# A change to a kernel

A Trainium2 kernel in Tile for eight cores. Each change is traced through the code before it is run; then its result is given, and at the end why.

## The inputs

From the reference program:

~~~python
D_MODEL = 1024
BATCH = 1
SEQ = 1024
DEPTH = 1
SB_HEAD_DIM = 64
SB_WIDTH = D_MODEL // 4
SB_HEADS = SB_WIDTH // SB_HEAD_DIM
SB_BLOCK = 128
DN_HEAD_DIM = 128
DN_WIDTH = D_MODEL // 2
DN_HEADS = DN_WIDTH // DN_HEAD_DIM
DN_CONV = 4
DN_CHUNK = 64
HG_VAL_DIM = 64
HG_KEY_DIM = 64
HG_WIDTH = D_MODEL // 4
HG_HEADS = HG_WIDTH // HG_VAL_DIM
HG_KEY_WIDTH = HG_HEADS * HG_KEY_DIM
HG_CHUNK = 16
D_MIX = SB_WIDTH + DN_WIDTH + HG_WIDTH
SPLIT_SIZES = (SB_WIDTH, SB_WIDTH, SB_WIDTH,
               3 * DN_WIDTH, DN_WIDTH, DN_HEADS, DN_HEADS,
               HG_KEY_WIDTH, HG_KEY_WIDTH, HG_WIDTH, HG_WIDTH)
D_IN_PROJ = sum(SPLIT_SIZES)
D_FF = -(-8 * D_MODEL // (3 * 256)) * 256
EPS = 1e-6
kernel_name = "hybrid_sb_gdn_hgrn2_trunk"
_drawn_inputs = setup_float32
def setup_float32(seed: int = 0) -> dict:
    key = jax.random.key(0)
    ks = jax.random.split(key, 20)
    f32 = jnp.float32
    def gain(k, shape):
        return 1.0 + 0.02 * jax.random.normal(k, shape, f32)
    dt = jnp.exp(jax.random.uniform(ks[6], (DEPTH, DN_HEADS), f32, math.log(1e-3), math.log(1e-1)))
    return {
        "x": jax.random.normal(ks[0], (BATCH, SEQ, D_MODEL), f32),
        "norm1": gain(ks[1], (DEPTH, D_MODEL)),
        "w_in": jax.random.normal(ks[2], (DEPTH, D_MODEL, D_IN_PROJ), f32) * D_MODEL ** -0.5,
        "sb_gain": gain(ks[3], (DEPTH, SB_HEAD_DIM)),
        "dn_conv": jax.random.normal(ks[4], (DEPTH, DN_CONV, 3 * DN_WIDTH), f32) * DN_CONV ** -0.5,
        "dn_a_log": jnp.log(jax.random.uniform(ks[5], (DEPTH, DN_HEADS), f32, 1.0, 16.0)),
        "dn_dt_bias": dt + jnp.log(-jnp.expm1(-dt)),
        "dn_gain": gain(ks[7], (DEPTH, DN_HEAD_DIM)),
        "hg_lb_logits": 0.1 * jax.random.normal(ks[8], (DEPTH, HG_KEY_WIDTH), f32),
        "hg_gain": gain(ks[9], (DEPTH, HG_VAL_DIM)),
        "w_out": jax.random.normal(ks[10], (DEPTH, D_MIX, D_MODEL), f32) * D_MIX ** -0.5,
        "norm2": gain(ks[11], (DEPTH, D_MODEL)),
        "w_gate": jax.random.normal(ks[12], (DEPTH, D_MODEL, D_FF), f32) * D_MODEL ** -0.5,
        "w_up": jax.random.normal(ks[13], (DEPTH, D_MODEL, D_FF), f32) * D_MODEL ** -0.5,
        "w_down": jax.random.normal(ks[14], (DEPTH, D_FF, D_MODEL), f32) * D_FF ** -0.5,
        "final_norm": gain(ks[15], (D_MODEL,)),
    }
def setup_float32(seed=0):
    import zlib
    import numpy as np
    out = dict(_drawn_inputs(seed))
    spreads = {}
    factors = {'norm1': 3.024,
     'sb_gain': 5.097,
     'dn_gain': 7.365,
     'hg_gain': 8.0,
     'norm2': 4.456,
     'final_norm': 2.861}
    for name, (base, spread) in spreads.items():
        noise = np.random.default_rng([zlib.crc32(name.encode()), seed]).standard_normal(out[name].shape)
        drawn = base * np.exp(spread * noise) if base else spread * noise
        out[name] = __import__('jax').numpy.asarray(drawn.astype(out[name].dtype))
    for name, factor in factors.items():
        out[name] = (out[name] * factor).astype(out[name].dtype)
    return out
def setup_inputs():
    return {k: jnp.asarray(v).astype(jnp.bfloat16) for k, v in setup_float32(0).items()}
~~~

## The kernel

This version passes the check below. Parts that the changes do not touch are left out, as marked.

~~~python
import numpy as np
import ml_dtypes
import concourse.bass as bass
from concourse import mybir
from concourse.kernels.custom_comms.mesh import (
    tile_mesh_alltoall_device,
)
from concourse.libnrt import CoreAddress, get_dma_mask_from_physical, logical_to_physical_core_id
F32 = mybir.dt.float32
BF = mybir.dt.bfloat16
AF = mybir.ActivationFunctionType
OP = mybir.AluOpType
AX = mybir.AxisListType
EPS = 1e-6
LE = "natural_log_exp_and_others"
# ... lines 16 to 21 stand in the diff
    return {}
def _tables():
    i = np.arange(128)
    t = {}
    t["ident"] = np.eye(128)
    t["tri"] = (i[:, None] <= i[None, :]).astype(np.float64)
    t["negm"] = np.where(i[None, :] >= i[:, None], 0.0, -1e30)
    lm = []
    for s in LEVELS:
        m = np.zeros((128, 128))
# ... lines 32 to 35 left out
    t["lmask"] = np.concatenate(lm, 1)
    t["sbm"] = np.where(i[None, :] < i[:, None], 0.0, -1e30)
    a = np.arange(32)
    ps = i % 32
    hm = []
    for s in LOW:
        if s == 0:
            hm.append((ps[:, None] == a[None, :]).astype(np.float64))
        else:
            hm.append(((ps[:, None] // (2 * s) == a[None, :] // (2 * s)) & ((ps[:, None] // s) % 2 == 0)
                       & ((a[None, :] // s) % 2 == 1)).astype(np.float64))
    t["hmask"] = np.concatenate(hm, 1)
    t["bmask"] = (i[:, None] // 32 == i[None, :] // 32).astype(np.float64)
    return t
def kernel(tc, ins, outs):
    nc = tc.nc
    V, S, G, T, SP = nc.vector, nc.scalar, nc.gpsimd, nc.tensor, nc.sync
    act = S.activation
    tabs = _tables()
    x, w_in, out = ins["x"], ins["w_in"], outs[0]
    pid = nc.partition_id()
    spid = SP.partition_id()
    from contextlib import ExitStack
    st = ExitStack()
    with st:
        pers = st.enter_context(tc.sbuf_pool(name="pers", bufs=1))
        def P(shape, dt, name, pool=pers):
            return pool.tile(shape, dt, name=name)
        def banks(ps, two):
            def pp(dt=F32):
                return ps.tile([128, 512 if dt == F32 else 1024], dt, name="pp", tag="pp", bufs=4)
            def pq(dt=F32):
                n = 1024 if two else 512
# ... lines 69 to 86 stand in the diff
        V.memset(one1[:], 1.0)
        S.preload_act_table_set(LE)
        n12 = P([16, 128], BF, "n12")
        w_out_t = P([128, 8, 1024], BF, "w_out_t")
# ... lines 91 to 99 left out
        ab = ExitStack()
        phAB = ab.enter_context(tc.sbuf_pool(name="phAB", bufs=1))
        hT = P([128, 8, 1024], BF, "hT", phAB)
        w6 = P([128, 8, 384], BF, "w6", phAB)
        wab = P([128, 8, 2], BF, "wab", phAB)
        cvr = P([12, 128], BF, "cvr", phAB)
        scal = P([128, 2], BF, "scal", phAB)
        wz = P([128, 8, 768], BF, "wz", phAB)
        hTo = P([128, 8, 128], BF, "hTo", phAB)
        x_all = P([128, 8, 1024], BF, "x_all", phAB)
# ... lines 110 to 117 stand in the diff
        def ldw(j):
            off = SP.snap(A[j] + 64 * r4 + sel * (B[j] - A[j]) + 64 * selr)
            SP.dma_start(out=w6[:, :, 64 * j:64 * (j + 1)], in_=win_v[:, :, bass.ds(off, 64)])
# ... lines 121 to 144 stand in the diff
        SP.dma_start(out=gains[:, 64:128], in_=ins["hg_gain"][0:1, :].broadcast_to([128, 64]))
        SP.dma_start(out=gains[:, 128:256], in_=ins["dn_gain"][0:1, :].broadcast_to([128, 128]))
        SP.dma_start(out=x_own[:], in_=x[0, bass.ds(spid * 128, 128), :])
        wo = ins["w_out"][0]
        SP.dma_start(out=w_out_t[0:64, 0:4, :], in_=wo[0:256, :].rearrange("(h p) c -> p h c", p=64))
        SP.dma_start(out=w_out_t[64:128, 0:4, :], in_=wo[768:1024, :].rearrange("(h p) c -> p h c", p=64))
        SP.dma_start(out=w_out_t[:, 4:8, :], in_=wo[256:768, :].rearrange("(h p) c -> p h c", p=128))
        wgv = ins["w_gate"][0].rearrange("(k p) c -> p k c", p=128)
        wuv = ins["w_up"][0].rearrange("(k p) c -> p k c", p=128)
        for c in range(3):
            cs = slice(512 * c, 512 * c + 512)
            SP.dma_start(out=wg_t[:, :, cs], in_=wgv[:, :, cs])
            SP.dma_start(out=wu_t[:, :, cs], in_=wuv[:, :, cs])
# ... lines 158 to 161 left out
        ab.close()
        tile_mesh_alltoall_device(tc, recv[:], send[:], replica_groups=GROUP)
        with tc.psum_pool(name="psC", bufs=1) as psum, tc.manual_schedule(engines=ENG):
            _post(nc, tc, dict(locals()))
def norm_scale(E, ss, rstd, n_el):
# ... lines 167 to 175 stand in the diff
    T.transpose(pt[:, 0:16], E["n12"][:, :], ident[0:16, 0:16])
    V.tensor_copy(n12c[:], pt[:, 0:16])
# ... lines 178 to 184 stand in the diff
        G.tensor_tensor(sl, sl, bc(64), OP.mult)
    ssp = [pool.tile([128, 2], F32, name="ss", tag="ss", bufs=4) for _ in range(4)]
    ss = [ssp[n // 2][:, n % 2:n % 2 + 1] for n in range(8)]
# ... lines 188 to 248 stand in the diff
    G.tensor_tensor(E["hTo"][:], E["hT"][:, :, bass.ds(gpid * 128, 128)],
                    E["n1c"].unsqueeze(2).broadcast_to([128, 8, 128]), OP.mult)
def _gate_parts(nc, E, dn):
    V, T, G, S = nc.vector, nc.tensor, nc.gpsimd, nc.scalar
    act, pq, hTo, wz, gmul, gains = E["act"], E["pq"], E["hTo"], E["wz"], E["gmul"], E["gains"]
    ez = E["apool"].tile([128, 768], F32, name="ez", tag="ez")
    G.tensor_copy(gmul[:, 0:4, 0:64], gains[:, 0:64].unsqueeze(1).broadcast_to([128, 4, 64]))
    st = {}
    def mm(k):
        if k == 0:
            if dn:
                st["z"], st["g"] = pq()[:], pq()[:]
            else:
                t = pq()
# ... lines 263 to 265 left out
    def acts(i=None):
        if i in (None, 0):
            act(ez[:, 0:512], st["z"], AF.Exp, scale=-1.0)
            st["zs"] = E["apool"].tile([128, 512], F32, name="zs", tag="sgk" if dn else "f512", bufs=2 if dn else 3)
            act(st["zs"][:], st["z"], AF.Copy)
        if i in (None, 1):
            act(ez[:, 512:768], st["g"][:, 0:256], AF.Exp, scale=-1.0)
        if i in (None, 2):
            act(ez[:], ez[:], AF.Ln, bias=1.0)
        if i in (None, 3):
            act(ez[:], ez[:], AF.Exp, scale=-1.0)
    def fin():
        G.tensor_tensor(ez[:, 0:512], st["zs"][:], ez[:, 0:512], OP.mult)
        G.tensor_tensor(gmul[:, 0:4, 64:128], ez[:, 512:768].rearrange("p (h c) -> p h c", h=4),
# ... lines 280 to 284 left out
def _post(nc, tc, E):
    V, S, G, T, SP = nc.vector, nc.scalar, nc.gpsimd, nc.tensor, nc.sync
    act, ident, ins = E["act"], E["ident"], E["ins"]
    pp, pq = E["banks"](E["psum"], False)
    recv, gmul, w_out_t, x_own, n2c = E["recv"], E["gmul"], E["w_out_t"], E["x_own"], E["n2c"]
    wg_t, wu_t, P = E["wg_t"], E["wu_t"], E["P"]
# ... lines 291 to 296 left out
    for c in range(0, 1280, 512):
        cs, gs = slice(c, min(1280, c + 512)), slice(1536 + c, min(2816, 2048 + c))
        SP.dma_start(out=wg2[:, :, cs], in_=E["wgv"][:, :, gs])
        SP.dma_start(out=wu2[:, :, cs], in_=E["wuv"][:, :, gs])
# ... lines 301 to 303 left out
        SP.dma_start(out=wd_t[:, j:j2, :], in_=wdv[:, j:j2, :])
    SP.dma_start(out=fin_g[:], in_=ins["final_norm"].rearrange("(a c) -> a c", a=1).broadcast_to([128, 1024]))
# ... lines 306 to 326 left out
    def spin(n):
        for _ in range(n):
            T.matmul(warm[:], ident[:], w_out_t[:, 0, 0:512], start=True, stop=True)
    for kh in range(2):
        for hf in range(2):
            cs = slice(512 * hf, 512 * hf + 512)
# ... lines 333 to 336 left out
    for hf in range(2):
        cs = slice(512 * hf, 512 * hf + 512)
# ... lines 339 to 344 left out
    for hf in range(2):
        cs = slice(512 * hf, 512 * hf + 512)
        V.tensor_tensor(x1[:, cs], pso[hf][:], x_own[:, cs], OP.add)
    for hf in range(2):
        cs = slice(512 * hf, 512 * hf + 512)
# ... lines 350 to 386 left out
    for hf in range(2):
        cs = slice(512 * hf, 512 * hf + 512)
# ... lines 389 to 400 left out
    with tc.collective(replica_groups=GROUP, shared_outs=[every[:]], sems=7) as cc:
        for arm in tc.SwitchCoreId([ET.Pool, ET.SP, ET.Activation]):
# ... lines 403 to 408 left out
            else:
                SP.dma_start(out=ov[:, 0, :], in_=fin[:])
                cc.wait_entry_barrier(synchronizes=[every[:]])
                for r in range(1, 8):
                    n = bin(get_dma_mask_from_physical(phys[r], phys[0])).count("1")
                    cc.wait_inc(cc.sems[r - 1], n, acquire=[every[:, r, :]])
                    (SP if r % 2 == 0 else S).dma_start(out=ov[:, r, :], in_=every[:, r, :])
def _sb_hg(nc, tc, E):
    V, S, G, T = nc.vector, nc.scalar, nc.gpsimd, nc.tensor
    act = S.activation
    hT, w6, ident, identf = E["hT"], E["w6"], E["ident"], E["identf"]
    sbm, hmask, bmask, eps = E["sbm"], E["hmask"], E["bmask"], E["eps"]
    send, wz = E["send"], E["wz"]
    with (tc.sbuf_pool(name="shp", bufs=1) as pool, tc.psum_pool(name="ps_shp", bufs=1) as psum,
          tc.manual_schedule(engines=ENG)):
        pp, pq = E["pp"], E["pq"] = E["banks"](psum, True)
        def P(shape, dt, name):
            return pool.tile(shape, dt, name=name)
        f512 = lambda nm: pool.tile([128, 512], F32, name=nm, tag="f512", bufs=3)
# ... lines 428 to 434 left out
        early = {}
        def kk_mm(half, k):
            if k == 0:
                early["kk"] = pp()
# ... lines 439 to 448 stand in the diff
        def zsig(i):
            hh = i // 4
            L = 128 * (i + 1)
            r = slice(64 * hh, 64 * hh + 64)
            z = pq()
            qs = sbq[r, 128 * (i % 4):128 * (i % 4) + 128]
            for c0 in range(0, L, 512):
                c1 = min(L, c0 + 512)
                T.matmul(z[:, c0:c1], qs, kk[r, c0:c1], start=True, stop=False, skip_group_check=True)
            T.matmul(z[:, L - 128:L], ident[:], sbm, start=False, stop=True, skip_group_check=True)
            kps[i] = P([128, L], F32, "kp%d" % i)
            act(kps[i][:], z[:, 0:L], AF.Sigmoid, scale=-0.125)
        wts = {}
        def scan(i):
            L = 128 * (i + 1)
            Pt = pool.tile([128, 1026], F32, name="Pt", tag="Pt", bufs=2)
            G.memset(Pt[:, L:L + 1], 1.0)
            V.tensor_tensor_scan(Pt[:, 0:L][:, ::-1], kps[i][:][:, ::-1], zer[:].broadcast_to([128, L]), 1.0,
                                 OP.mult, OP.add)
            wts[i] = pool.tile([128, 1024], BF, name="wt", tag="hh", bufs=2)
            G.tensor_tensor(wts[i][:, 0:L], Pt[:, 1:L + 1], Pt[:, 0:L], OP.subtract)
        def tr(i, eng=None):
            L = 128 * (i + 1)
            pw = pp(BF)
            for j in range(i + 1):
                T.transpose(pw[:, 128 * j:128 * j + 128], wts[i][:, 128 * j:128 * j + 128], ident[:])
            wT = pool.tile([128, 1024], BF, name="wT", tag="wT", bufs=2)
            if eng is V:
                V.tensor_copy(wT[:, 0:L], pw[:, 0:L])
            else:
                act(wT[:, 0:L], pw[:, 0:L], AF.Copy)
            wts[i] = wT
# ... lines 481 to 484 left out
        def proj(slot):
            ps = pp()
            for k in range(8):
                for hh in range(2):
                    T.matmul(ps[64 * hh:64 * hh + 64, :], w6[:, k, 64 * slot:64 * slot + 64],
# ... lines 490 to 496 stand in the diff
        zsig(3)
        kk_ev(1)
        scan(3)
        zsig(7)
        scan(7)
        hf_ps = proj(2)
        kk_ = P([128, 512], BF, "kk_")
        act(kk_[:], hf_ps[:], AF.Sigmoid, scale=-1.0)
        zsig(6)
        hq_ps = proj(3)
# ... lines 507 to 511 left out
        S.preload_act_table_set(LE)
# ... lines 513 to 516 left out
        act(t1[:], t1[:], AF.Exp, scale=-1.0)
        act(t1[:], t1[:], AF.Ln, bias=1.0)
# ... lines 519 to 522 left out
        V.scalar_tensor_tensor(logf[:], hf_ps[:], 0.0, t1[:], OP.min, OP.subtract)
        b = P([128, 512], F32, "b")
        for c in range(4):
            cs = slice(128 * c, 128 * c + 128)
            V.tensor_tensor_scan(b[:, cs], logf[:, cs], zer[:].broadcast_to([128, 128]), 0.0, OP.add, OP.add)
# ... lines 528 to 536 left out
        bc = b[:].rearrange("p (c t) -> p c t", t=128)
# ... lines 538 to 567 left out
        gmm, gacts, gfin, gfin2 = _gate_parts(nc, E, False)
# ... lines 569 to 599 left out
        qdec = P([128, 512], BF, "qdec")
        G.tensor_tensor(qdec[:], qq[:], e[:], OP.mult)
        kvp = pp()
        for hh in range(2):
# ... lines 604 to 615 left out
        for hh in range(2):
# ... lines 617 to 661 left out
        for hh in range(2):
# ... lines 663 to 690 left out
        spin = lambda n: [T.matmul(warm[:], ident[:], wz[:, 0, 0:512], start=True, stop=True) for _ in range(n)]
        ops_ = pp()
        for n in range(8):
            c, hh = n % 4, n // 4
            T.matmul(ops_[:, 64 * n:64 * n + 64], ST[:, n, :], VI[:, n, 64:128], start=True, stop=False)
            T.matmul(ops_[:, 64 * n:64 * n + 64], qdec[:, 128 * c:128 * c + 128], Sbf[:, n, :], start=False, stop=True)
        spin(6)
# ... lines 698 to 703 left out
        def red(u):
            V.tensor_reduce(ssx[:, 8 * u:8 * u + 8], sqs[u][:].rearrange("p (n c) -> p n c", n=8), axis=AX.X, op=OP.add)
            norm_scale(E, ssx[:, 8 * u:8 * u + 8], ssx[:, 8 * u:8 * u + 8], 64)
        def put(u):
            V.tensor_tensor(send[:, :, 64 * u:64 * u + 64], srcs[u].rearrange("p (n c) -> p n c", n=8),
                            ssx[:, 8 * u:8 * u + 8].unsqueeze(2).broadcast_to([128, 8, 64]), OP.mult)
# ... lines 710 to 714 left out
def _dn(nc, tc, E):
    V, S, G, T = nc.vector, nc.scalar, nc.gpsimd, nc.tensor
    act = S.activation
    hT, w6, wab, cvr, scal = E["hT"], E["w6"], E["wab"], E["cvr"], E["scal"]
    ident, tri, negm, lmask, eps, one1 = (E[k] for k in ("ident", "tri", "negm", "lmask", "eps", "one1"))
    send, wz = E["send"], E["wz"]
    with (tc.sbuf_pool(name="dnp", bufs=1) as pool, tc.psum_pool(name="ps_dnp", bufs=1) as psum,
          tc.manual_schedule(engines=ENG)):
        pp, pq = E["pp"], E["pq"] = E["banks"](psum, False)
        def P(shape, dt, name, tag=None):
            return pool.tile(shape, dt, name=name, tag=tag or name)
        E["apool"] = pool
# ... lines 727 to 733 stand in the diff
                T.matmul(ps[:], w6[:, k, 128 * slot[j]:128 * slot[j] + 128], hT[:, k, 512 * half:512 * half + 512],
                         start=k == 0, stop=k == 7)
                if k % step == step - 1 and k < 7:
                    yield
            dst = pre[j][:, 3 + 512 * half:3 + 512 * half + 512]
            if eng is V:
# ... lines 740 to 762 stand in the diff
        xa = P([128, 8], F32, "xa")
# ... lines 764 to 890 stand in the diff
        brk = P([128, 8], F32, "brk")
        V.tensor_tensor(brk[:], beta[:], rk[:], OP.mult)
# ... lines 893 to 899 stand in the diff
            pv4 = lambda t, h: t[g][:].rearrange("p (b h s) -> p b h s", h=2, s=s)[:, :, h, :]
            q1 = pp()
            for c in range(4):
                n = 4 * g + c
                T.matmul(q1[:, 64 * c:64 * c + 64].rearrange("p (b s) -> p b s", s=s), N[:, n, :], v1(X, n, 0),
                         start=True, stop=True)
            msk = lmask[:, 64 * li:64 * li + 64]
            if s == 64:
                V.tensor_tensor(v4(Q, 0), q1[:, 0:256].rearrange("p (n s) -> p n s", n=4),
                                msk.unsqueeze(1).broadcast_to([128, 4, 64]), OP.mult)
            else:
                V.tensor_tensor(Q[:, 4 * g:4 * g + 4, :].rearrange("p n (b h s) -> p n b h s", h=2, s=s)[:, :, :, 0, :],
                                q1[:, 0:256].rearrange("p (n b s) -> p n b s", n=4, s=s),
                                msk.rearrange("p (b s) -> p b s", s=s).unsqueeze(1).broadcast_to([128, 4, 64 // s, s]),
                                OP.mult)
            yield
            if li < 6:
                for n in range(4 * g, 4 * g + 4):
                    T.matmul(pv(XP, n, 0), Y[:, n, :], v1(Q, n, 0), start=False, stop=False, skip_group_check=True)
                act(v4(X, 0), pv4(XP, 0), AF.Copy)
            for n in range(4 * g, 4 * g + 4):
                T.matmul(pv(YP, n, 1), Q[:, n, :], v1(Y, n, 1), start=False, stop=False, skip_group_check=True)
            if g == 1:
                act(v4(Y, 1), pv4(YP, 1), AF.Copy)
            else:
                V.tensor_copy(v4(Y, 1), pv4(YP, 1))
        Vt = P([128, 8, 128], BF, "Vt")
        def convv(g):
            ps = pp()
# ... lines 929 to 935 stand in the diff
            act(Vt[:, 4 * g:4 * g + 4, :], ps[:].rearrange("p (n c) -> p n c", n=4), AF.Silu)
            yield
        VK = P([128, 8, 256], BF, "VK")
        KA = P([128, 8, 256], BF, "KA")
        b8 = lambda a: a.unsqueeze(2).broadcast_to([128, 8, 128])
        ktm = P([128, 8, 128], BF, "ktm")
        def ktok():
            ptk = pp(BF)
            for n in range(8):
                T.transpose(ptk[:, 128 * n:128 * n + 128], sil[:, 1, 128 * n:128 * n + 128], ident[:])
            return ptk
        def ktok2(ptk):
# ... lines 948 to 957 stand in the diff
                n = 4 * g + c
                T.matmul(ps2[:, 128 * c:128 * c + 128], sil[:, 1, 128 * n:128 * n + 128], sil[:, 0, 128 * n:128 * n + 128],
                         start=True, stop=True)
            return ps2
        def attd(g, ps2, c):
            n = 4 * g + c
# ... lines 964 to 1011 stand in the diff
        gmm, gacts, gfin, gfin2 = _gate_parts(nc, E, True)
        for li in range(7):
            lg = [level(li, g) for g in range(2)]
            next(lg[0])
            next(lg[1])
# ... lines 1017 to 1024 stand in the diff
        RT = P([128, 8, 128], BF, "RT", "pre1")
        def uw(n):
            ps = pp()
            T.matmul(ps[:, 0:256], Y[:, n, :], VK[:, n, :], start=True, stop=True)
            act(UW[:, n, :], ps[:, 0:256], AF.Copy, scale=brk[:, n:n + 1])
        def prt(n):
            ps = pp()
            T.matmul(ps[:, 0:256], UW[:, n, 128:256], KA[:, n, :], start=True, stop=True)
            V.tensor_copy(PT[:, n, :], ps[:, 0:128])
            V.tensor_tensor(RT[:, n, :], ps[:, 128:256], qdec[:, n, :], OP.add)
        for n in range(10):
            if n < 8:
# ... lines 1037 to 1044 stand in the diff
        OPS = [pq(), pq()]
        warm = pp()
        spin = lambda n: [T.matmul(warm[:], ident[:], wz[:, 0, 0:512], start=True, stop=True) for _ in range(n)]
        sso = P([128, 8], F32, "sso")
        jk = P([128, 128], BF, "jk")
        ssq = P([128, 8], F32, "ssq")
        V.tensor_scalar(ssq[:], sst[:, 0:8], 128.0 * EPS, None, OP.mult)
        def onorm(lo, hi):
            V.scalar_tensor_tensor(sso[:, lo:hi], sso[:, lo:hi], 1.0 / 128, ssq[:, lo:hi], OP.mult, OP.add)
            act(sso[:, lo:hi], sso[:, lo:hi], AF.Ln)
            act(sso[:, lo:hi], sso[:, lo:hi], AF.Exp, scale=-0.5)
        for n in range(8):
            o = OPS[n % 2][:, 128 * (n // 2):128 * (n // 2) + 128]
            if n < 7:
                ps = pp()
                T.matmul(ps[:, 0:128], KA[:, n, 0:128], UW[:, n, 0:128], start=True, stop=n == 0)
                if n > 0:
                    T.matmul(ps[:, 0:128], PT[:, n, :], Sb[:, n, :], start=False, stop=True)
                    V.scalar_tensor_tensor(Sb[:, n + 1, :], Sf[(n + 1) % 2][:], cd[:, n:n + 1], ps[:, 0:128], OP.mult, OP.add)
                    if n < 6:
                        V.scalar_tensor_tensor(Sf[n % 2][:], Sf[(n + 1) % 2][:], cd[:, n:n + 1], ps[:, 0:128], OP.mult, OP.add)
                else:
                    V.tensor_copy(Sb[:, 1, :], ps[:, 0:128])
                    V.tensor_copy(Sf[0][:], ps[:, 0:128])
# ... lines 1069 to 1082 stand in the diff
                onorm(0, 7)
        for u, lo, hi in ((0, 0, 4), (1, 0, 3), (1, 3, 4)):
            if hi == 4 and u == 1:
                onorm(7, 8)
            V.tensor_tensor(send[:, 2 * lo + u:2 * hi - 1 + u:2, :],
                            OPS[u][:, 128 * lo:128 * hi].rearrange("p (n c) -> p n c", c=128),
                            sso[:, 2 * lo + u:2 * hi - 1 + u:2].unsqueeze(2).broadcast_to([128, hi - lo, 128]), OP.mult)
        gfin2()
~~~

## The check

Each version is built for the chip and then run in the instruction-level simulator with its race detector on. The run must end, and the outputs must be finite and agree with the reference within bounds. A version can fail by a data race, a semaphore race, a deadlock, NaN or inf, wrong values, a read of memory that it has not written, or a refusal by the build. The simulator fills memory that was never written with NaN and refuses most reads of bytes that still belong to an earlier tile. Tile gives a tile its slot at its first write; tiles of one tag take their slots in the order in which the code first writes them, while other ready work may be reordered; a deadlock over slots is found when the kernel is built.

## Change 1, to the kernel above

~~~diff
--- before.py
+++ after.py
@@ -16,6 +16,7 @@
 GROUP = [list(range(8))]
 ET = mybir.EngineType
 ENG = {ET.Activation, ET.DVE, ET.PE, ET.Pool}
+NQ = 4
 LEVELS = (1, 2, 4, 8, 16, 32, 64)
 LOW = (16, 8, 4, 2, 1, 0)
 def input_shard_spec():
@@ -69,18 +70,18 @@
                 return ps.tile([128, n if dt == F32 else 2 * n], dt, name="pq", tag="pq", bufs=2 if two else 4)
             return pp, pq
         ident = P([128, 128], BF, "ident")
-        cst_f = P([128, 128 * 2 + 64], F32, "cst_f")
-        cst_b = P([128, 448 + 128 + 192 + 128], BF, "cst_b")
-        f_np = np.concatenate([tabs["tri"], tabs["negm"], tabs["ident"][:, 0:64]], 1).astype(np.float32)
-        b_np = np.concatenate([tabs["lmask"], tabs["sbm"], tabs["hmask"], tabs["bmask"]], 1).astype(ml_dtypes.bfloat16)
+        cst_f = P([128, 64], F32, "cst_f")
+        cst_b = P([128, 448 + 128 * 4 + 192], BF, "cst_b")
+        b_np = np.concatenate([tabs[k] for k in ("tri", "negm", "lmask", "sbm", "hmask", "bmask")], 1)
         d_id = nc.inline_tensor(tabs["ident"].astype(ml_dtypes.bfloat16), name="c_id")
-        d_f = nc.inline_tensor(f_np, name="c_f")
-        d_b = nc.inline_tensor(b_np, name="c_b")
-        tri, negm, identf = cst_f[:, 0:128], cst_f[:, 128:256], cst_f[0:64, 256:320]
-        lmask = cst_b[:, 0:448]
-        sbm = cst_b[:, 448:576]
-        hmask = cst_b[:, 576:768]
-        bmask = cst_b[:, 768:896]
+        d_f = nc.inline_tensor(tabs["ident"][:, 0:64].astype(np.float32), name="c_f")
+        d_b = nc.inline_tensor(b_np.astype(ml_dtypes.bfloat16), name="c_b")
+        identf = cst_f[0:64, :]
+        tri, negm = cst_b[:, 0:128], cst_b[:, 128:256]
+        lmask = cst_b[:, 256:704]
+        sbm = cst_b[:, 704:832]
+        hmask = cst_b[:, 832:1024]
+        bmask = cst_b[:, 1024:1152]
         eps = P([128, 1], F32, "eps")
         V.memset(eps[:], EPS)
         one1 = P([128, 1], BF, "one1")
@@ -110,8 +111,8 @@
         r4 = spid % 4
         sel = spid // 4
         selr = sel * r4
-        A = [0, 256, 3080, 2824, 512, 3336]
-        B = [1280, 1344, 1792, 1856, 768, 832]
+        A = [256, 0, 3080, 2824, 512, 3336]
+        B = [1280, 1344, 768, 832, 1792, 1856]
         win_v = w_in[0].rearrange("(k p) c -> p k c", p=128)
         def ldx(n):
             SP.dma_start(out=x_all[:, n, :], in_=x[0, 128 * n:128 * (n + 1), :])
@@ -121,24 +122,22 @@
         S.dma_start(out=ident[:], in_=d_id[:, :])
         S.dma_start(out=n12[0:8, :], in_=ins["norm1"][0, :].rearrange("(k p) -> k p", p=128))
         S.dma_start(out=n12[8:16, :], in_=ins["norm2"][0, :].rearrange("(k p) -> k p", p=128))
-        for n in range(4):
+        for n in range(8):
             ldx(n)
         for j in range(2):
             ldw(j)
-        for n in range(4, 8):
-            ldx(n)
         for j in range(2):
             off = SP.snap(2816 + 4 * j + r4)
             SP.dma_start(out=wab[:, :, j:j + 1], in_=win_v[:, :, bass.ds(off, 1)])
-        for j in range(2, 6):
-            ldw(j)
-        SP.dma_start(out=cst_f[:], in_=d_f[:, :])
-        SP.dma_start(out=cst_b[:], in_=d_b[:, :])
         for j in range(3):
             off = SP.snap(512 * j + 128 * r4)
             SP.dma_start(out=cvr[4 * j:4 * j + 4, :], in_=ins["dn_conv"][0, :, bass.ds(off, 128)])
         SP.dma_start(out=scal[:, 0:1], in_=ins["dn_a_log"][0:1, bass.ds(r4, 1)].broadcast_to([128, 1]))
         SP.dma_start(out=scal[:, 1:2], in_=ins["dn_dt_bias"][0:1, bass.ds(r4, 1)].broadcast_to([128, 1]))
+        SP.dma_start(out=cst_b[:], in_=d_b[:, :])
+        for j in range(2, 6):
+            ldw(j)
+        SP.dma_start(out=cst_f[:], in_=d_f[:, :])
         SP.dma_start(out=wz[:, :, 0:512], in_=win_v[:, :, 2304:2816])
         SP.dma_start(out=wz[:, :, 512:768], in_=win_v[:, :, 3592:3848])
         SP.dma_start(out=gains[:, 0:64], in_=ins["sb_gain"][0:1, :].broadcast_to([128, 64]))
@@ -167,9 +166,9 @@
     act = E["act"]
     act(rstd, ss, AF.Ln, bias=E["eps"][:], scale=1.0 / n_el)
     act(rstd, rstd, AF.Exp, scale=-0.5)
-def _phase_a(nc, tc, E, dn, hook):
+def _phase_a(nc, tc, E, dn):
     V, S, G, T = nc.vector, nc.scalar, nc.gpsimd, nc.tensor
-    act, pp, ident = E["act"], E["pp"], E["ident"]
+    act, pp, pq, ident = E["act"], E["pp"], E["pq"], E["ident"]
     x_all, hT, w6, wab, n12c, n1c = E["x_all"], E["hT"], E["w6"], E["wab"], E["n12c"], E["n1c"]
     pool = E["apool"]
     pt = pp(BF)
@@ -178,7 +177,7 @@
     bc = lambda n: n1c.unsqueeze(2).broadcast_to([128, 8, n])
     def fold(j):
         sl = w6[:, :, 64 * j:64 * j + 64]
-        if j == 1 and not dn:
+        if j == 0 and not dn:
             for d in range(2):
                 G.tensor_tensor(E["kkd"][:, :, 64 * d:64 * d + 64], sl, bc(64), OP.mult)
             return
@@ -188,61 +187,64 @@
     ptts = {}
     def square(n):
         src = x_all[:, n, :]
-        if n in (3, 6):
-            jv = pool.tile([128, 1024], BF, name="jv", tag="wT", bufs=2)
+        if n in (2, 4, 6):
+            jv = pool.tile([128, 1024], BF, name="jv", tag="hh", bufs=1 if dn else 2)
             V.scalar_tensor_tensor(jv[:], src, 1.0, src, OP.mult, OP.mult, accum_out=ss[n])
         else:
             junk = pool.tile([128, 1024], BF, name="junk", tag="wT", bufs=2)
             act(junk[:], src, AF.Square, accum_out=ss[n])
+    def norm(p):
+        norm_scale(E, ssp[p][:], ssp[p][:], 1024)
+    def hh(n):
+        src = x_all[:, n, :]
+        if n in (0, 1, 3):
+            G.tensor_scalar(src, src, ss[n], 1.0, OP.mult, OP.mult)
+        else:
+            V.tensor_scalar(src, src, ss[n], None, OP.mult)
     def trans(n):
-        hh = pool.tile([128, 1024], BF, name="hh", tag="hh", bufs=2)
-        V.tensor_scalar(hh[:], x_all[:, n, :], ss[n], None, OP.mult)
-        ptts[n] = pp(BF)
+        ptts[n] = pp(BF) if n % 2 == 0 else pq(BF)
         for k in range(8):
-            T.transpose(ptts[n][:, 128 * k:128 * k + 128], hh[:, 128 * k:128 * k + 128], ident[:])
+            T.transpose(ptts[n][:, 128 * k:128 * k + 128], x_all[:, n, 128 * k:128 * k + 128], ident[:])
     def evac(n):
-        src = ptts[n][:].rearrange("p (k t) -> p k t", k=8)
-        if n in (5, 7):
+        src = ptts[n][:, 0:1024].rearrange("p (k t) -> p k t", k=8)
+        if n in (3, 5, 7):
             act(hT[:, :, 128 * n:128 * n + 128], src, AF.Copy)
         else:
             V.tensor_copy(hT[:, :, 128 * n:128 * n + 128], src)
     square(0)
-    norm_scale(E, ss[0], ss[0], 1024)
     square(1)
-    norm_scale(E, ss[1], ss[1], 1024)
+    norm(0)
+    square(2)
+    hh(0)
+    hh(1)
+    trans(0)
     square(3)
-    trans(0)
-    square(2)
-    norm_scale(E, ssp[1][:], ssp[1][:], 1024)
-    for j in range(6):
-        fold(j)
-        if dn and j == 1:
-            G.tensor_tensor(wab[:], wab[:], bc(2), OP.mult)
+    square(4)
+    norm(1)
+    square(5)
+    norm(2)
     trans(1)
+    hh(2)
+    hh(3)
+    square(6)
+    fold(0)
+    fold(1)
+    if dn:
+        G.tensor_tensor(wab[:], wab[:], bc(2), OP.mult)
+    else:
+        for j in range(2, 6):
+            fold(j)
+    square(7)
+    norm(3)
+    trans(2)
+    trans(3)
     evac(0)
-    square(4)
-    square(5)
-    trans(2)
-    evac(1)
-    square(6)
-    norm_scale(E, ssp[2][:], ssp[2][:], 1024)
-    trans(3)
-    evac(2)
-    square(7)
-    norm_scale(E, ssp[3][:], ssp[3][:], 1024)
-    trans(4)
-    evac(3)
-    trans(5)
-    hook(0)
-    trans(6)
-    evac(4)
-    evac(5)
-    trans(7)
-    hook(1)
-    evac(6)
-    evac(7)
-    hook(2)
-    hook(3)
+    for n in range(4, 8):
+        hh(n)
+        trans(n)
+    for n in (1, 3, 2, 5, 4, 7, 6):
+        evac(n)
+    return fold
 def _hto(nc, E):
     G = nc.gpsimd
     gpid = G.partition_id()
@@ -439,10 +441,9 @@
             T.matmul(early["kk"][:], kkd[:, k, :], hT[:, k, 512 * half:512 * half + 512], start=k == 0, stop=k == 7)
         def kk_ev(half):
             V.tensor_copy(kk[:, 512 * half:512 * half + 512], early["kk"][:])
-        def hook(n):
-            for k in range(2 * n, 2 * n + 2):
-                kk_mm(0, k)
-        _phase_a(nc, tc, E, False, hook)
+        _phase_a(nc, tc, E, False)
+        for k in range(8):
+            kk_mm(0, k)
         _hto(nc, E)
         S.preload_act_table_set("sigmoid_and_others")
         kps = {}
@@ -490,7 +491,7 @@
                              hT[:, k, 512 * hh:512 * hh + 512], start=k == 0, stop=k == 7)
             return ps
         kk_ev(0)
-        sq_ps = proj(0)
+        sq_ps = proj(1)
         act(sbq[:], sq_ps[:], AF.Copy)
         for k in range(8):
             kk_mm(1, k)
@@ -727,7 +728,10 @@
         pre = [P([128, 1032], BF, "pre%d" % j) for j in range(3)]
         for j in range(3):
             G.memset(pre[j][:, 0:3], 0.0)
-        slot = {1: 0, 2: 1, 0: 2}
+        slot = {1: 0, 0: 1, 2: 2}
+        Qz = [P([128, 8, 128], BF, "Qz%d" % i) for i in range(NQ)]
+        for i in range(4):
+            G.memset(Qz[i][:], 0.0)
         def proj(j, half, eng, step):
             ps = pp()
             for k in range(8):
@@ -740,23 +744,27 @@
                 V.tensor_copy(dst, ps[:])
             else:
                 act(dst, ps[:], AF.Copy)
-        pk0 = proj(1, 0, V, 2)
         run = lambda gen: [None for _ in gen]
         cw = P([128, 12], F32, "cw")
-        dg = P([128, 12, 128], BF, "dg")
-        def hook(n):
-            next(pk0, None)
-            if n == 1:
-                pt = pp(BF)
-                T.transpose(pt[:, 0:12], cvr[:, :], ident[0:12, 0:12])
-                V.tensor_copy(cw[:], pt[:, 0:12])
-                for c in (4, 5, 6, 7):
-                    G.tensor_tensor(dg[:, c, :], ident[:], cw[:, c:c + 1].broadcast_to([128, 128]), OP.mult)
-        _phase_a(nc, tc, E, True, hook)
+        dg = P([128, 8, 128], BF, "dg")
+        fold = _phase_a(nc, tc, E, True)
         abp = pp()
-        for n in range(8):
+        def ab(n):
             for k in range(8):
                 T.matmul(abp[:, 2 * n:2 * n + 2], hT[:, k, 128 * n:128 * n + 128], wab[:, k, :], start=k == 0, stop=k == 7)
+        def diag(j, row):
+            for t in range(4):
+                G.tensor_tensor(dg[:, 4 * row + t, :], ident[:], cw[:, 4 * j + t:4 * j + t + 1].broadcast_to([128, 128]), OP.mult)
+        ab(0)
+        ab(1)
+        run(proj(1, 0, V, 8))
+        pt = pp(BF)
+        T.transpose(pt[:, 0:12], cvr[:, :], ident[0:12, 0:12])
+        V.tensor_copy(cw[:], pt[:, 0:12])
+        V.tensor_scalar(cw[:, 4:8], cw[:, 4:8], 0.5, None, OP.mult)
+        diag(1, 0)
+        for n in range(2, 8):
+            ab(n)
         abv = abp[:, 0:16].rearrange("p (n j) -> p j n", j=2)
         sc32 = P([128, 2], F32, "sc32")
         V.tensor_copy(sc32[:], scal[:])
@@ -764,127 +772,141 @@
         V.tensor_scalar(xa[:], abv[:, 0, :], sc32[:, 1:2], None, OP.add)
         ea = P([128, 8], F32, "ea")
         V.scalar_tensor_tensor(ea[:], xa[:], -1.0, xa[:], OP.mult, OP.min)
+        act(sc32[:, 0:1], sc32[:, 0:1], AF.Exp)
         act(ea[:], ea[:], AF.Exp)
         act(ea[:], ea[:], AF.Ln, bias=1.0)
-        act(sc32[:, 0:1], sc32[:, 0:1], AF.Exp)
+        S.preload_act_table_set("exp_and_others")
         beta = P([128, 8], F32, "beta")
-        act(beta[:], abv[:, 1, :], AF.Exp, scale=-1.0)
+        act(beta[:], abv[:, 1, :], AF.Tanh, scale=0.5)
         V.tensor_scalar(sc32[:, 0:1], sc32[:, 0:1], -1.0, None, OP.mult)
+        run(proj(1, 1, V, 8))
+        gg = P([128, 8], F32, "gg")
         V.scalar_tensor_tensor(ea[:], xa[:], 0.0, ea[:], OP.max, OP.add)
-        gg = P([128, 8], F32, "gg")
         V.tensor_scalar(gg[:], ea[:], sc32[:, 0:1], None, OP.mult)
-        grow = P([128, 8, 128], F32, "grow", "g4")
-        G.tensor_copy(grow[:], gg[:].unsqueeze(2).broadcast_to([128, 8, 128]))
+        ghl = P([128, 2, 8], BF, "ghl")
+        V.tensor_copy(ghl[:, 0, :], gg[:])
+        V.tensor_tensor(ghl[:, 1, :], gg[:], ghl[:, 0, :], OP.subtract)
         X = P([128, 8, 128], BF, "X")
         Y = P([128, 8, 128], BF, "Y")
         idb = ident[:].unsqueeze(1).broadcast_to([128, 8, 128])
         mh = P([128, 8], F32, "mh")
+        for j in range(2, 4):
+            fold(j)
         G.memset(mh[:], -0.5)
-        Qz = [P([128, 8, 128], BF, "Qz%d" % i) for i in range(4)]
-        for i in range(2):
-            G.memset(Qz[i][:], 0.0)
-        for j in (2, 0):
-            for t in range(4):
-                c = 4 * j + t
-                G.tensor_tensor(dg[:, c, :], ident[:], cw[:, c:c + 1].broadcast_to([128, 128]), OP.mult)
-        for i in range(2, 4):
-            G.memset(Qz[i][:], 0.0)
-        _hto(nc, E)
+        G.tensor_copy(X[:], idb)
+        for j in range(4, 6):
+            fold(j)
+        G.tensor_copy(Y[:], idb)
         sil = P([128, 2, 1024], BF, "sil")
         sst = P([128, 16], F32, "sst")
-        def conv(j, half, step=4):
+        def convk(half):
             ps = pp()
             for t in range(4):
-                T.matmul(ps[:], dg[:, 4 * j + t, :], pre[j][:, 512 * half + t:512 * half + t + 512], start=t == 0, stop=t == 3)
-                if t % step == step - 1 and t < 3:
-                    yield
-            cs = slice(512 * half, 512 * half + 512)
-            if j == 0:
-                act(sil[:, j, cs], ps[:], AF.Silu)
+                T.matmul(ps[:], dg[:, t, :], pre[1][:, 512 * half + t:512 * half + t + 512], start=t == 0, stop=t == 3)
+            th = pool.tile([128, 512], F32, name="th", tag="sgk", bufs=2)
+            act(th[:], ps[:], AF.Tanh)
+            return ps, th
+        def silk(half, ps, th):
+            V.scalar_tensor_tensor(sil[:, 1, 512 * half:512 * half + 512], th[:], 1.0, ps[:], OP.add, OP.mult)
+        acq = [P([128, 512], F32, "cq%d" % h) for h in range(2)]
+        def convq(half, t):
+            acc = acq[half]
+            src = pre[0][:, 512 * half + t:512 * half + t + 512]
+            if t == 0:
+                V.tensor_scalar(acc[:], src, cw[:, 0:1], None, OP.mult)
             else:
-                sgk = pool.tile([128, 512], F32, name="sgk", tag="sgk", bufs=2)
-                act(sgk[:], ps[:], AF.Exp, scale=-1.0)
-                act(sgk[:], sgk[:], AF.Ln, bias=1.0)
-                act(sgk[:], sgk[:], AF.Exp, scale=-1.0)
-                yield
-                V.tensor_tensor(sil[:, j, cs], ps[:], sgk[:], OP.mult)
+                V.scalar_tensor_tensor(acc[:], src, cw[:, t:t + 1], acc[:], OP.mult, OP.add)
+        def silq(half):
+            act(sil[:, 0, 512 * half:512 * half + 512], acq[half][:], AF.Silu)
         def square(j, half, eng):
             cs = slice(512 * half, 512 * half + 512)
             sq = sqt[half]
             eng.tensor_tensor(sq[:], sil[:, j, cs], sil[:, j, cs], OP.mult)
-        def sumsq(j):
+        def sumsq(j, halves=(0, 1)):
             sp = pp()
-            for n in range(8):
+            for n in [4 * h + c for h in halves for c in range(4)]:
                 T.matmul(sp[:, n:n + 1], sqt[n // 4][:, 128 * (n % 4):128 * (n % 4) + 128], one1[:], start=True, stop=True)
-            V.tensor_scalar(sst[:, 8 * j:8 * j + 8], sp[:, 0:8], EPS, None, OP.add)
+            a, b = 4 * halves[0], 4 * halves[-1] + 4
+            V.tensor_scalar(sst[:, 8 * j + a:8 * j + b], sp[:, a:b], EPS, None, OP.add)
         sqt = [P([128, 512], BF, "sqt%d" % i) for i in range(2)]
-        cg = [conv(1, 0), conv(1, 1)]
-        next(cg[0])
-        run(proj(1, 1, V, 8))
-        run(cg[0])
-        V.tensor_scalar(beta[:], beta[:], 1.0, None, OP.add)
-        V.reciprocal(beta[:], beta[:])
-        next(cg[1])
+        ssk = sst[:, 8:16]
+        rk2 = P([128, 8], F32, "rk2")
+        brk2 = P([128, 8], F32, "brk2")
+        N = P([128, 8, 128], BF, "N")
+        Em = P([128, 8, 128], F32, "Em")
+        gram = {}
+        def knorm(h):
+            hs = slice(4 * h, 4 * h + 4)
+            sumsq(1, (h,))
+            V.reciprocal(rk2[:, hs], ssk[:, hs])
+            V.tensor_tensor(brk2[:, hs], beta[:, hs], rk2[:, hs], OP.mult)
+        def grams(g):
+            gram[g] = pp()
+            for c in range(4):
+                n = 4 * g + c
+                kc = sil[:, 1, 128 * n:128 * n + 128]
+                T.matmul(gram[g][:, 128 * c:128 * c + 128], kc, kc, start=True, stop=True)
+        def nmat(g):
+            for c in range(4):
+                n = 4 * g + c
+                V.scalar_tensor_tensor(N[:, n, :], gram[g][:, 128 * c:128 * c + 128], brk2[:, n:n + 1], Em[:, n, :],
+                                       OP.mult, OP.mult)
+        def emat(h):
+            for n in range(4 * h, 4 * h + 4):
+                act(Em[:, n, :], rowb[h][:, 128 * (n % 4):128 * (n % 4) + 128], AF.Exp, bias=ngc[:, n:n + 1])
+        ck0 = convk(0)
         gcp = pp()
-        T.matmul(gcp[:, 0:8], tri, gg[:], start=True, stop=True)
+        for u in range(2):
+            T.matmul(gcp[:, 0:8], tri, ghl[:, u, :], start=u == 0, stop=u == 1)
         gc = P([128, 8], F32, "gc")
+        ngc = P([128, 8], F32, "ngc")
         rowb = [pq(), pq()]
         for n in range(8):
-            T.matmul(rowb[n // 4][:, 128 * (n % 4):128 * (n % 4) + 128], grow[:, n, :], tri, start=True, stop=True)
-        run(proj(2, 0, S, 8))
+            for u in range(2):
+                T.matmul(rowb[n // 4][:, 128 * (n % 4):128 * (n % 4) + 128], ghl[:, u, n:n + 1].broadcast_to([128, 128]), tri,
+                         start=u == 0, stop=u == 1, skip_group_check=True)
+        erow = P([128, 1024], BF, "erow")
+        V.tensor_scalar(beta[:], beta[:], 0.5, 0.5, OP.mult, OP.add)
+        silk(0, *ck0)
         square(1, 0, V)
-        V.tensor_copy(X[:], idb)
-        V.tensor_copy(Y[:], idb)
         V.tensor_copy(gc[:], gcp[:, 0:8])
-        run(cg[1])
-        square(1, 1, V)
-        Em = P([128, 8, 128], F32, "Em")
-        for h in range(2):
-            for n in range(4 * h, 4 * h + 4):
-                V.scalar_tensor_tensor(Em[:, n, :], rowb[h][:, 128 * (n % 4):128 * (n % 4) + 128], gc[:, n:n + 1], negm,
-                                       OP.subtract, OP.min)
-            act(Em[:, 4 * h:4 * h + 4, :], Em[:, 4 * h:4 * h + 4, :], AF.Exp)
+        V.tensor_scalar(ngc[:], gc[:], -1.0, None, OP.mult)
         glast = P([128, 8], F32, "glast")
         for h in range(2):
             V.tensor_copy(glast[:, 4 * h:4 * h + 4], rowb[h][:].rearrange("p (n t) -> p n t", n=4)[:, :, 127])
         kds = P([128, 8], F32, "kds")
         V.tensor_tensor(kds[:], glast[:], gc[:], OP.subtract)
-        erow = P([128, 1024], BF, "erow")
         for h in range(2):
             act(erow[:, 512 * h:512 * h + 512], rowb[h][:], AF.Exp)
-        sumsq(1)
-        ssk = sst[:, 8:16]
-        rk2 = P([128, 8], F32, "rk2")
-        V.reciprocal(rk2[:], ssk)
-        brk2 = P([128, 8], F32, "brk2")
-        V.tensor_tensor(brk2[:], beta[:], rk2[:], OP.mult)
+        ck1 = convk(1)
+        knorm(0)
+        grams(0)
+        for h in range(2):
+            T.matmul(rowb[h][:], ident[:], negm.unsqueeze(1).broadcast_to([128, 4, 128]), start=False, stop=True,
+                     skip_group_check=True)
+        silk(1, *ck1)
+        square(1, 1, V)
+        emat(0)
+        emat(1)
+        knorm(1)
+        grams(1)
+        nmat(0)
+        nmat(1)
         rk = P([128, 8], F32, "rk")
         G.tensor_tensor(rk[:], ssk, mh[:], OP.pow)
+        diag(2, 1)
         cd = P([128, 8], F32, "cd")
         act(cd[:], glast[:], AF.Exp)
         egc = P([128, 8], F32, "egc")
         act(egc[:], gc[:], AF.Exp)
         act(kds[:], kds[:], AF.Exp)
         S.preload_act_table_set("silu_and_others")
+        run(proj(0, 0, S, 8))
+        _hto(nc, E)
         XP, YP = [pq(), pq()], [pq(), pq()]
-        for g in range(2):
-            T.matmul(XP[g][:], ident[:], X[:, 4 * g:4 * g + 4, :], start=True, stop=False,
-                     skip_group_check=True)
-        N = P([128, 8, 128], BF, "N")
-        for g in range(2):
-            ps = pp()
-            for c in range(4):
-                n = 4 * g + c
-                kc = sil[:, 1, 128 * n:128 * n + 128]
-                T.matmul(ps[:, 128 * c:128 * c + 128], kc, kc, start=True, stop=True)
-            for c in range(4):
-                n = 4 * g + c
-                V.scalar_tensor_tensor(N[:, n, :], ps[:, 128 * c:128 * c + 128], brk2[:, n:n + 1], Em[:, n, :],
-                                       OP.mult, OP.mult)
-        run(proj(0, 0, S, 8))
-        for g in range(2):
-            T.matmul(YP[g][:], ident[:], X[:, 4 * g:4 * g + 4, :], start=True, stop=False,
-                     skip_group_check=True)
+        for t in (XP, YP):
+            for g in range(2):
+                T.matmul(t[g][:], ident[:], X[:, 4 * g:4 * g + 4, :], start=True, stop=False, skip_group_check=True)
         V.tensor_scalar(egc[:], egc[:], -1.0, None, OP.mult)
         irk = P([128, 8], F32, "irk")
         V.tensor_tensor(irk[:], ssk, rk[:], OP.mult)
@@ -893,7 +915,7 @@
         V.tensor_tensor(kds[:], kds[:], rk[:], OP.mult)
         def level(li, g):
             s = LEVELS[li]
-            Q = Qz[li % 4]
+            Q = Qz[li % NQ]
             v1 = lambda t, n, h: t[:, n, :].rearrange("p (b h s) -> p b h s", h=2, s=s)[:, :, h, :]
             v4 = lambda t, h: t[:, 4 * g:4 * g + 4, :].rearrange("p n (b h s) -> p (n b) h s", h=2, s=s)[:, :, h, :]
             pv = lambda t, n, h: t[g][:, 128 * (n % 4):128 * (n % 4) + 128].rearrange("p (b h s) -> p b h s", h=2, s=s)[:, :, h, :]
@@ -929,7 +951,7 @@
             for c in range(4):
                 n = 4 * g + c
                 for t in range(4):
-                    T.matmul(ps[:, 128 * c:128 * c + 128], pre[2][:, 128 * n + t:128 * n + t + 128], dg[:, 8 + t, :],
+                    T.matmul(ps[:, 128 * c:128 * c + 128], pre[2][:, 128 * n + t:128 * n + t + 128], dg[:, 4 + t, :],
                              start=t == 0, stop=t == 3)
                 if c == 1:
                     yield
@@ -948,10 +970,11 @@
             act(ktm[:], ptk[:].rearrange("p (n c) -> p n c", n=8), AF.Copy)
             G.tensor_tensor(VK[:, :, 128:256], ktm[:], b8(egc[:]), OP.mult)
             G.tensor_tensor(KA[:, :, 0:128], ktm[:], b8(kds[:]), OP.mult)
-        qdec = P([128, 8, 128], BF, "qdec", "dg")
+        qdec = P([128, 8, 128], BF, "qdec")
         vgen = [convv(0), convv(1)]
-        pg2 = proj(2, 1, S, 4)
-        pgen = proj(0, 1, S, 4)
+        pg = [proj(0, 1, S, 4), proj(2, 0, S, 4), proj(2, 1, S, 4)]
+        p = [pg[0], pg[0], pg[1], pg[1], pg[2], pg[2]]
+        step = lambda i: next(p[i], None)
         def attp(g):
             ps2 = pp()
             for c in range(4):
@@ -964,48 +987,60 @@
             V.scalar_tensor_tensor(KA[:, n, 128:256], ps2[:, 128 * c:128 * c + 128], rk[:, n:n + 1], Em[:, n, :],
                                    OP.mult, OP.mult)
         at = {}
+        def vk(g):
+            gs = slice(4 * g, 4 * g + 4)
+            G.tensor_tensor(VK[:, gs, 0:128], Vt[:, gs, :], irk[:, gs].unsqueeze(2).broadcast_to([128, 4, 128]), OP.mult)
         def fill_a(li):
             if li == 0:
                 at["k"] = ktok()
-            elif li == 1:
-                next(pg2, None)
-            elif li == 2:
-                next(pgen, None)
+            elif li in (1, 2):
+                step(2 * li - 1)
             elif li == 3:
-                run(conv(0, 0))
+                step(5)
             elif li == 4:
+                next(vgen[0], None)
+            elif li == 5:
                 next(vgen[1], None)
-            elif li == 5:
                 attd(0, at[0], 0)
                 attd(0, at[0], 1)
             elif li == 6:
                 gmm(0)
                 gmm(1)
-                gmm(2)
                 attd(0, at[0], 2)
                 attd(0, at[0], 3)
         def fill_b(li):
             if li == 0:
+                step(0)
                 ktok2(at["k"])
-                next(pg2, None)
+                convq(0, 0)
+                convq(0, 1)
             elif li == 1:
-                next(pgen, None)
+                step(2)
+                convq(0, 2)
+                convq(0, 3)
+                silq(0)
+            elif li == 2:
+                step(4)
+                convq(1, 0)
+                convq(1, 1)
+            elif li == 3:
                 next(vgen[0], None)
-            elif li == 2:
-                next(vgen[0], None)
-            elif li == 3:
-                run(conv(0, 1))
+                convq(1, 2)
+                convq(1, 3)
+                silq(1)
                 G.tensor_tensor(qdec[:], sil[:, 0, :].rearrange("p (n c) -> p n c", n=8),
                                 erow[:].rearrange("p (n c) -> p n c", n=8), OP.mult)
             elif li == 4:
+                vk(0)
+                next(vgen[1], None)
+                at[0] = attp(0)
+            elif li == 5:
                 next(vgen[1], None)
                 S.preload_act_table_set(LE)
-                G.tensor_tensor(VK[:, :, 0:128], Vt[:], b8(irk[:]), OP.mult)
+                vk(1)
+                at[1] = attp(1)
                 square(0, 0, G)
                 square(0, 1, G)
-                at[0] = attp(0)
-            elif li == 5:
-                at[1] = attp(1)
             elif li == 6:
                 for c in range(4):
                     attd(1, at[1], c)
@@ -1017,8 +1052,8 @@
             fill_a(li)
             for g in range(2):
                 next(lg[g], None)
-            if li < 3:
-                G.memset(Qz[li % 4][:], 0.0)
+            if li < 7 - NQ:
+                G.memset(Qz[li][:], 0.0)
             fill_b(li)
         UW = P([128, 8, 256], BF, "UW", "g4")
         PT = P([128, 8, 128], BF, "PT", "pre0")
@@ -1037,8 +1072,8 @@
                 uw(n)
             if n >= 2:
                 prt(n - 2)
-            if n in (3, 4, 5, 6, 7):
-                gmm(n)
+            if n in (4, 6):
+                gmm(n // 2)
         sumsq(0)
         Sf = [P([128, 128], F32, "Sf%d" % i) for i in range(2)]
         Sb = P([128, 8, 128], BF, "Sb", "pre2")
@@ -1069,14 +1104,18 @@
             T.matmul(o, KA[:, n, 128:256], UW[:, n, 0:128], start=True, stop=n == 0)
             if n > 0:
                 T.matmul(o, RT[:, n, :], Sb[:, n, :], start=False, stop=True)
-            spin(1 if n < 7 else 6)
+            if n < 2:
+                gmm(4 + 2 * n)
+                gmm(5 + 2 * n)
+            else:
+                spin(1 if n < 7 else 6)
             act(jk[:], o, AF.Square, accum_out=sso[:, n:n + 1])
-            if n == 0:
+            if n == 2:
                 gacts(0)
                 gacts(1)
-            elif n == 1:
+            elif n == 3:
                 gacts(2)
-            elif n == 2:
+            elif n == 4:
                 gacts(3)
                 gfin()
             elif n == 6:
~~~

### Trace

1. The diff, in order.
 - `NQ = 4` is added; `Qz` is indexed by `li % NQ`.
 - Constants: `cst_f` shrinks to [128,64] fp32; `cst_b` grows to 1152 bf16 columns and now holds `tri` and `negm`.
 - `A`/`B` column tables are permuted; the order of the loads changes.
 - `_phase_a` loses its hook, scales `x_all` in place, transposes through `pp` and `pq`, and returns `fold`.
 - `_sb_hg`: the kk matmuls follow phase A; `sq_ps = proj(1)`.
 - `_dn` setup: `slot` map, `Qz`, `dg` of 8 rows, `ab`, `diag`, halved key taps.
 - `_dn` gates: `beta` by Tanh, `ghl` as a hi/lo bf16 split of `gg`.
 - `_dn` conv: key by Tanh, query by `convq` on Vector.
 - `_dn` decay: `rowb` is built from two matmuls per chunk, `negm` is added by matmul, `emat` takes exp straight from PSUM.
 - `_dn` fills, `vk`, `gmm` and `gacts` are redistributed.

2. Constants. `np.concatenate` gives 128+128+448+128+192+128 = 1152, against `448 + 128 * 4 + 192` = 1152. `lmask` 256:704, `sbm` 704:832, `hmask` 832:1024, `bmask` 1024:1152 all match. -1e30 lies in bf16's range, and `ident` times it gives only zeros off the diagonal, so no NaN there. This closes.

3. Column tables. For core 5, `sel` = 1 and `r4` = 1, so the offset is B[j] + 64 + 64. Query, key and value start at 768, 1280 and 1792. New B gives k,k,q,q,v,v, matching `slot = {1: 0, 0: 1, 2: 2}`. New A puts sb key in slot 0 and query in slot 1, matching `if j == 0 and not dn` and `proj(1)`.

4. Phase A in place. Does `hh(0)` overwrite `x_all` before `square(0)` reads it? `square(0)`, `square(1)`, `norm(0)` come first in the code, so the tracked read-before-write order holds. Pairs: `norm(1)` follows `square(2)` and `square(3)`; `norm(2)` follows 4 and 5; `norm(3)` follows 6 and 7. Each `hh(n)` follows its norm.

5. PSUM slots in phase A. In `_sb_hg`, `pq` has 2 slots: `trans(1)`, `trans(3)`, then `trans(5)` needs `evac(1)` or `evac(3)`. On Vector `evac(1)` follows `hh(4..7)`, which need only norms; on ScalarE `evac(3)` needs `trans(3)`, already issued. `pp` holds pt,0,2,4,6; the fifth needs only the early `pt` copy. No cycle. The bf16 `pq` tile is 2048 wide there and 1024 in `_dn`; `[:, 0:1024]` fits both.

6. Conv operands. `convq(half, t)` reads `pre[0]` from 512*half+t over 512 columns. Half 0, t=3 reads 3..514, what `proj(0, 0, ...)` writes. Half 1 needs `proj(0,1)`: `step(0)` in `fill_b(0)`, `step(1)` in `fill_a(1)`; `convq(1, 0)` runs in `fill_b(2)`. Value halves finish at `step(3)` and `step(5)`, by `fill_a(3)`; `convv(0)` first runs in `fill_b(3)`. `vk(0)` in `fill_b(4)` follows the second `next(vgen[0])`, which writes `Vt`. `dg[:, 4 + t, :]` comes from `diag(2, 1)`. All written first.

7. `gmm`: 0,1 in `fill_a(6)`; 2,3 from `n in (4, 6)`; 4..7 at n=0,1 of the last loop. All eight precede `gacts(0)` at n=2. Closed.

8. Sigmoid forms. `cw[:, 4:8]` is halved, so `(tanh(p)+1)*p` with p=x/2 is silu. `beta` becomes 0.5*tanh+0.5 before `knorm(0)`. Correct.

9. The `rowb` accumulation. `rowb[h]` is 512 fp32, one bank. For each n, `start=u == 0, stop=u == 1` on columns 128*(n%4). The Trainium skill's PSUM page says a first matmul clears the written bits of the whole 2 KiB bank on the quadrants it writes, leaving data.
 - n=0: u=0 clears the bank and sets bits on 0:128; u=1 adds there. Bits: block 0.
 - n=1: u=0 clears the bank, block 0 included, and sets block 1; u=1 adds. Bits: block 1.
 - n=2: likewise; bits: block 2.
 - n=3: bits: block 3 only. The data of blocks 0..2 is intact and right.
 Reads by `glast` and `erow` come here in the code, and get right data.

10. Does the later mask matmul add to this? It is `T.matmul(rowb[h][:], ident[:], negm..., start=False, stop=True, skip_group_check=True)` over all 512 columns. On block 3 the bits are set, so it adds. On blocks 0, 1 and 2 the bits are clear, so it overwrites: the cumulative sums are replaced by 0 or -1e30. Does anything set those bits between? The matmuls between (`convk(1)`, `sumsq`, `grams`) write other `pp` tiles; Vector and ScalarE writes do not touch the bits. `skip_group_check` only silences a group check. By contrast `XP` opens with one start over all 512 columns before its later additions.

11. What follows. `emat` computes exp(`rowb` + `ngc`), with `ngc` = -gc per partition. For six of eight chunks the unmasked upper entries become exp(-gc_i) instead of exp(gc_j - gc_i). `gg` is negative, so -gc is positive and grows down the chunk. Size: a = h·w has spread about 3 because `norm1` is scaled by 3.024, the bias is about -7 to -2.3, the rate A is 1 to 16. For a middle head, bias -4.6, mean softplus is about 0.13; times 8 times 128 gives about 130. fp32 exp overflows above about 88. So inf in `Em` is expected in at least one head.

12. `nmat` multiplies `gram` by `brk2` and `Em` into `N`, so inf goes to `N`; where `v1(X, n, 0)` holds zeros, the matmul forms 0 times inf, NaN, and `Q` carries it into `XP` and `YP`. Were every head's decay under 88, `Em` would still be finite and wrong.

13. Other places. `XP` and `YP` take four `pq` slots, two freed by `emat`; `pp` in this stretch cycles ck0, gcp, ck1, sp, gram0, sp, gram1, with each reuse behind a Vector read already issued. No deadlock. `qdec` leaves tag "dg" and is written in `fill_b(3)` before use. SBUF growth is a few KiB with the total not formable.

14. Weighing. The bank-wide clear of step 9 is met on every schedule and makes the mask matmul overwrite three of four blocks per bank. The overflow comes before any comparison of values, so non-finite values are the likelier first failure; plain wrong values rank second.

Verdict before the run: it produces NaN or inf (chance of passing: 9 in 100).

### Result

The version produced NaN or inf.

~~~text
concourse.bass_interp.WorkerFailure: Worker process crashed during simulation: 5 (exit code 1), 6 (exit code 1), 7 (exit code 1), 8 (exit code 1)
Worker 5 raised bass_rust.NonfiniteError: dt.float32@pq_1375_set:[[512, 128], [1, 128]]_acted has 7021 nonfinite elements, 42.852783203125%
(The other workers' errors are in this exception's `raised`, and on stderr.)
~~~

## Trying a fix

Steps 9 and 10 found this; step 11 gave the overflow. `pq_1375_set`, read as 128 by 128, is a `rowb` block in `emat`. Its 7021 nonfinite elements equal 118·119/2, the unmasked triangle of rows 10 to 127, where exp(-gc) overflows. Each bank needs a single start.

~~~diff
--- before.py
+++ after.py
@@ -865,5 +865,5 @@
             for u in range(2):
                 T.matmul(rowb[n // 4][:, 128 * (n % 4):128 * (n % 4) + 128], ghl[:, u, n:n + 1].broadcast_to([128, 128]), tri,
-                         start=u == 0, stop=u == 1, skip_group_check=True)
+                         start=n % 4 == 0 and u == 0, stop=u == 1, skip_group_check=True)
         erow = P([128, 1024], BF, "erow")
         V.tensor_scalar(beta[:], beta[:], 0.5, 0.5, OP.mult, OP.add)
~~~

Only the first matmul of each bank now clears the bits. The other three blocks find theirs clear, overwrite, and then add the low part, so all 512 columns keep set bits and the mask adds. Unmasked exponents become gc_j - gc_i, at most about zero. No tile or byte is added. The risk is a later fault that the crash hid, in the query convolution, the fills or the bf16 split; the traced orders of these hold. Chance of passing: 84 in 100.

The patched version passed the check.

The run confirms that one start per bank is enough: the mask now adds in all four blocks, and no second fault showed in the simulator; the patched version was not run on a chip. It cures the fault. The patch changes one flag, adds no tile or matmul and gives up no part of the change. No other printed place needs it: `zsig` and `XP` start a bank once before adding to it.

## Why change 1 failed

The rule is that of the Trainium skill's PSUM page, and the simulator follows the written bits: a `start` clears the bits of the whole bank on its quadrants and keeps the data.

Before the change the same per-block starts were harmless. No matmul accumulated into `rowb` afterwards, because Vector applied `negm` while it wrote `Em`.

On a chip this does harm too: the page measured the bank-wide clear on trn2, silently giving wrong sums.

The trace in hindsight. Steps 9 and 10 hold and decided it. The passing run of the patched version, which alters only a start flag, bears them out.

Step 11's figure for "a middle head" (0.13 times 8 times 128 is about 133) was an estimate over a whole chunk. The reported count implies a steeper head, past 88 within eleven rows. That settles the doubt left in step 12 about decay staying under 88, for the worker shown at least.

The spread of NaN through `N` and `Q` in step 12 was not seen, since the activation stopped first. The lines of steps 2 to 8 and 13 stand unchanged in the patched version.

To carry over. When a change adds a `start=False` matmul over a PSUM bank that was filled block by block, write down which columns have their written bits set when it runs, namely those that the last `start=True` matmul in that bank and the matmuls after it have written on the same quadrants, if no transpose of 1- or 2-byte elements has written that bank since; `skip_group_check=True` removes the group check, not the clear.
